# A change to a kernel

A Trainium2 kernel in raw Bass for eight cores. Each change is traced through the code before it is run; then its result is given, and at the end why.

## The inputs

From the reference program:

~~~python
D_MODEL = 1024
BATCH = 4
SEQ = 4096
DEPTH = 2
DEC_BATCH = 32
DEC_SEQ = 32
PAST_LEN = 4096
CHUNK = 64
N_MIXERS = 2
N_ATTN_LAYERS = (DEPTH + 1) // 2
N_GMLP_LAYERS = DEPTH // 2
HEAD_DIM = 64
N_HEADS = D_MODEL // HEAD_DIM
N_KV_HEADS = 4
GQA_GROUP = N_HEADS // N_KV_HEADS
WINDOW = 128
WIN_CHUNKS = WINDOW // CHUNK
QKV_DIM = (N_HEADS + 2 * N_KV_HEADS) * HEAD_DIM
GMLP_CHUNK = 128
GMLP_HALF = 3 * D_MODEL
GMLP_GROUPS = 8
GMLP_GROUP_DIM = GMLP_HALF // GMLP_GROUPS
D_FF = 4 * D_MODEL
PLE_DIM = 256
EPS = 1e-6
NEG_INF = -1e30
kernel_name = 'hybrid_swa_sink_gmlp_stream_step'
def setup_inputs(seed: int = 0) -> dict:
    key = jax.random.key(seed)
    ks = jax.random.split(key, 24)
    f32 = jnp.float32
    nrm = lambda k, shape, scale: jax.random.normal(k, shape, f32) * scale
    win_rows = min(WINDOW, PAST_LEN)
    return {
        'x_prompt': nrm(ks[0], (BATCH, SEQ, D_MODEL), 1.0),
        'x_sample': nrm(ks[1], (DEC_BATCH, DEC_SEQ, D_MODEL), 1.0),
        'p_prompt': nrm(ks[2], (DEPTH, BATCH, SEQ, PLE_DIM), 1.0),
        'p_sample': nrm(ks[3], (DEPTH, DEC_BATCH, DEC_SEQ, PLE_DIM), 1.0),
        'cache_k': nrm(ks[4], (N_ATTN_LAYERS, DEC_BATCH, win_rows, N_KV_HEADS, HEAD_DIM), 1.0),
        'cache_v': nrm(ks[5], (N_ATTN_LAYERS, DEC_BATCH, win_rows, N_KV_HEADS, HEAD_DIM), 1.0),
        'g_mix': 1.0 + nrm(ks[6], (DEPTH, D_MODEL), 0.05),
        'g_ffn': 1.0 + nrm(ks[7], (DEPTH, D_MODEL), 0.05),
        'g_ple': 1.0 + nrm(ks[8], (DEPTH, D_MODEL), 0.05),
        'attn_w_qkv': nrm(ks[9], (N_ATTN_LAYERS, D_MODEL, QKV_DIM), D_MODEL ** -0.5),
        'attn_q_norm': 1.0 + nrm(ks[10], (N_ATTN_LAYERS, HEAD_DIM), 0.05),
        'attn_k_norm': 1.0 + nrm(ks[11], (N_ATTN_LAYERS, HEAD_DIM), 0.05),
        'attn_sinks': nrm(ks[12], (N_ATTN_LAYERS, N_HEADS), 1.0),
        'attn_w_o': nrm(ks[13], (N_ATTN_LAYERS, N_HEADS * HEAD_DIM, D_MODEL), (N_HEADS * HEAD_DIM) ** -0.5),
        'gmlp_w_uv': nrm(ks[14], (N_GMLP_LAYERS, D_MODEL, 2 * GMLP_HALF), D_MODEL ** -0.5),
        'gmlp_v_norm': 1.0 + nrm(ks[15], (N_GMLP_LAYERS, GMLP_HALF), 0.05),
        'gmlp_w_s': nrm(ks[16], (N_GMLP_LAYERS, GMLP_GROUPS, GMLP_CHUNK, GMLP_CHUNK), 0.5 * GMLP_CHUNK ** -0.5),
        'gmlp_b_s': 1.0 + nrm(ks[17], (N_GMLP_LAYERS, GMLP_GROUPS, GMLP_CHUNK), 0.02),
        'gmlp_w_out': nrm(ks[18], (N_GMLP_LAYERS, GMLP_HALF, D_MODEL), GMLP_HALF ** -0.5),
        'ffn_w1': nrm(ks[19], (DEPTH, D_MODEL, D_FF), D_MODEL ** -0.5),
        'ffn_w2': nrm(ks[20], (DEPTH, D_FF, D_MODEL), D_FF ** -0.5),
        'ple_w_proj': nrm(ks[21], (DEPTH, PLE_DIM, D_MODEL), PLE_DIM ** -0.5),
        'ple_w_gate': nrm(ks[22], (DEPTH, D_MODEL, D_MODEL), D_MODEL ** -0.5),
    }
~~~

## The kernel

This version passes the check below. Parts that the changes do not touch are left out, as marked.

~~~python
from contextlib import ExitStack
import numpy as np
import concourse.bass as bass
import concourse.mybir as mybir
from concourse.bass_utils import run_bass_kernel_spmd
F32 = mybir.dt.float32
BF16 = mybir.dt.bfloat16
AF = mybir.ActivationFunctionType
ALU = mybir.AluOpType
AX = mybir.AxisListType
EPS = 1e-6
N_HEADS = 16
SLOPES = [2.0 ** (-8.0 * (h + 1) / N_HEADS) for h in range(N_HEADS)]
NEG = -32768.0
NST = 2
TPS = 8
TP = TPS * 128
TMAX = TP + 128
NTOK = NST * TP + 128
NWB = 6
SLOT = 4096
AW = 73728 // 2
CN_G = 0
CN_QK = 48
CN_QS = 50
CN_SINK = 58
CN_VG = 74
CN_N = 98
GCOL = {"n0": 0, "nh": 0, "gn": 8, "fn0": 16, "fn1": 24, "pn0": 32, "pn1": 40}
def groups_of(st):
    return [(0, 512), (512, 512)] + ([(TP, 128)] if st == NST - 1 else [])
def tiles_of(t0, n):
    return range(t0 // 128, (t0 + n) // 128)
def norm_tail(st, ph, gi):
    out = [("rs", st, ph, gi)]
    if not ph.startswith("fn"):
        out += [("ap", st, ph, gi, c) for c in range(8)]
    return out
def merged(*parts):
    live = [[list(p), float(t), 0.0] for p, t in parts]
    out = []
    while live:
        s = min(live, key=lambda x: x[2] / x[1])
        if not s[0]:
            live.remove(s)
            continue
        steps, cost = s[0].pop(0)
        s[2] += cost
        out += steps
    return out
def flat(bundles):
    return [s for steps, _ in bundles for s in steps]
def qkv_bundles(st, gi, n, halo=False):
    out, wait = [], []
    chunks = [("kp", st, gi, p) for p in range(2)]
    tiles = [0] if halo else list(tiles_of(*groups_of(st)[gi]))
    cost = 8 * max(n, 128)
    for c in chunks:
        out.append(([c + (0,)] + wait + [c + (1,)], cost))
        wait = [("hb",) + c]
    for t in tiles:
        out.append(([("vp", st, gi, t)] + wait, 8 * 256))
        wait = []
    if not halo:
        for c in range(8):
            q = ("qp", st, gi, c)
            out.append(([q + (0,)] + wait + [q + (1,)], cost))
            wait = [("hb",) + q]
    out.append((wait, 0))
    return out
def rest_norm_bundles(st):
    out = []
    todo = ([("nh", "h")] if st == 0 else []) + [("n0", gi) for gi in range(1, len(groups_of(st)))]
    for ph, gi in todo:
        for c in range(8):
            out.append(([("sq", st, ph, gi, c)] + ([("nm", st, ph, gi, c - 1)] if c else []), 1024))
        out.append(([("nm", st, ph, gi, 7)] + norm_tail(st, ph, gi), 0))
    return out
def attn_bundles(st, tiles):
    units = [(t, g) for t in tiles for g in range(4)]
    out = []
    for i in range(len(units) + 3):
        if i < len(units):
            for half in range(2):
                out.append(([("sc", st) + units[i] + (half,)], 1024))
        if 2 <= i < len(units) + 2:
            out.append(([("pv", st) + units[i - 2]], 1024))
        if i >= 3 and units[i - 3][1] == 3:
            out.append(([("tr", st, units[i - 3][0])], 1024))
    return out
def sample_bundles(st):
    out = []
    for g in range(4):
        for kt in range(5):
            out.append(([("ss", st, g, kt)], 1024))
        out.append(([("spv", st, g)], 2560))
    out.append(([("tr", st, TPS)], 1024))
    return out
def wo_bundles(st, gi, n):
    out = []
    for dc in range(8):
        steps = [("wo", st, gi, dc), ("cp", st, "fn0", gi, dc), ("sq", st, "fn0", gi, dc)]
        if dc >= 2:
            steps.append(("nm", st, "fn0", gi, dc - 2))
        out.append((steps, 8 * max(n, 128)))
    out.append(([("nm", st, "fn0", gi, 6), ("nm", st, "fn0", gi, 7)] + norm_tail(st, "fn0", gi), 0))
    return out
def blocks8(kind, st, tag, ph, ng):
    seq = [(dc, gi) for dc in range(6) for gi in range(ng)] + [(dc, gi) for gi in range(ng) for dc in (6, 7)]
    out, wait = [], []
    for dc, gi in seq:
        out.append((kind, st) + tag + (dc, gi))
        out += wait
        if kind == "wx":
            out.append(("cp", st, ph, gi, dc))
        out.append(("sq", st, ph, gi, dc))
        wait = [("nm", st, ph, gi, dc)] + (norm_tail(st, ph, gi) if dc == 7 else [])
    return out, wait
def ffn_steps(st, l, wait):
    ng = len(groups_of(st))
    out = []
    for f in range(32):
        for gi in range(ng):
            out.append(("w1", st, l, f, gi))
            out += wait
            wait = []
    more, wait = blocks8("w2", st, (l,), "pn%d" % l, ng)
    return out + more, wait
def ple_bundles(st, l, gi, n, wait):
    out = []
    for dc in range(8):
        steps = [("pg", st, l, gi, dc)]
        if dc == 1 or (dc == 0 and n < 512):
            steps += wait
            wait = []
        if l == 0 and dc >= 1:
            steps.append(("sq", st, "gn", gi, dc - 1))
        if l == 0 and dc >= 2:
            steps.append(("nm", st, "gn", gi, dc - 2))
        out.append((steps, 10 * max(n, 128)))
    wait = []
    if l == 0:
        wait = [("sq", st, "gn", gi, 7), ("nm", st, "gn", gi, 6), ("nm", st, "gn", gi, 7)] + norm_tail(st, "gn", gi)
    return out, wait
def gmlp_steps(st, wait):
    grp = groups_of(st)
    ng = len(grp)
    out = []
    for gi in range(ng):
        for j in range(2):
            for i, t in enumerate(tiles_of(*grp[gi])):
                out.append(("vv", st, gi, j, t))
                if wait and i == 1:
                    out += wait
                    wait = []
    for j in range(2, 8):
        for gi in range(ng):
            out += [("vv", st, gi, j, t) for t in tiles_of(*grp[gi])]
    out += [("rv", st, gi) for gi in range(ng)]
    queue = []
    for g in range(8):
        for j in range(3):
            for gi in range(ng):
                out.append(("uu", st, g, j, gi))
                queue.append(("sp", st, g, j, gi))
                if len(queue) > 6:
                    out.append(queue.pop(0))
    out += queue
    more, wait = blocks8("wx", st, (), "fn1", ng)
    return out + more, wait
def stage_order(st):
    last = st == NST - 1
    grp = groups_of(st)
    ng = len(grp)
    out = [("begin", st)]
    if st == 0:
        for c in range(8):
            out += [("sq", 0, "n0", 0, c), ("nm", 0, "n0", 0, c)]
        out += norm_tail(0, "n0", 0)
    out += merged((qkv_bundles(st, 0, 512), 65536 + 8192), (rest_norm_bundles(st), 9500 * (ng - 1)))
    if st == 0:
        out += flat(qkv_bundles(0, "h", 128, halo=True))
    rest = [b for gi in range(1, ng) for b in qkv_bundles(st, gi, grp[gi][1])]
    out += merged((attn_bundles(st, range(0, 4)), 58000), (rest, 74000 * (1.25 if last else 1)))
    out += merged((attn_bundles(st, range(4, 8)), 58000), (wo_bundles(st, 0, 512), 33000))
    if not last:
        out.append(("halo", st))
        out += flat(wo_bundles(st, 1, 512))
    else:
        out += merged((sample_bundles(st), 31000), (wo_bundles(st, 1, 512), 33000))
        out += flat(wo_bundles(st, 2, 128))
    steps, wait = ffn_steps(st, 0, [])
    out += steps
    for gi in range(ng):
        bundles, wait = ple_bundles(st, 0, gi, grp[gi][1], wait)
        out += flat(bundles)
    steps, wait = gmlp_steps(st, wait)
    out += steps
    steps, wait = ffn_steps(st, 1, wait)
    out += steps
    for gi in range(ng):
        bundles, wait = ple_bundles(st, 1, gi, grp[gi][1], wait)
        if not last and gi == 1:
            pre = [([("sq", 1, "n0", 0, c)] + ([("nm", 1, "n0", 0, c - 1)] if c else []), 1500) for c in range(8)]
            pre.append(([("nm", 1, "n0", 0, 7)] + norm_tail(1, "n0", 0), 1500))
            out += merged((bundles, 41000), (pre, 24000))
        else:
            out += flat(bundles)
    return out
ORDER = [s for st in range(NST) for s in stage_order(st)]
class Count:
    def __init__(self):
        self.n = 0
        self.at = {}
    def mark(self, key):
        self.n += 1
        self.at[key] = self.n
    def __getitem__(self, key):
        return self.at[key]
WBLOCKS = []
for _st in range(NST):
    WBLOCKS += [("wkv", _st), ("wq0", _st), ("wq1", _st), ("wo0", _st), ("wo1", _st)]
    for _l in range(2):
        if _l == 1:
            WBLOCKS += [("v%d" % j, _st) for j in range(8)]
            WBLOCKS += [("u%d" % j, _st) for j in range(8)]
            WBLOCKS += [("x%d" % j, _st) for j in range(8)]
        WBLOCKS += [("a%d%d" % (_l, j), _st) for j in range(8)]
        WBLOCKS += [("b%d%d" % (_l, j), _st) for j in range(8)]
        WBLOCKS += [("p%d" % _l, _st), ("g%d0" % _l, _st), ("g%d1" % _l, _st)]
WIDX = {b: i for i, b in enumerate(WBLOCKS)}
def weights_of(s):
    k, st = s[0], s[1]
    if k in ("kp", "vp"):
        return ["wkv"]
    if k == "qp":
        return ["wq%d" % (s[3] // 4)]
    if k == "wo":
        return ["wo%d" % (s[3] // 4)]
    if k == "w1":
        return ["a%d%d" % (s[2], s[3] // 4)]
    if k == "w2":
        return ["b%d%d" % (s[2], s[3])]
    if k == "pg":
        return ["p%d" % s[2], "g%d%d" % (s[2], s[4] // 4)]
    if k == "vv":
        return ["v%d" % s[3]]
    if k == "uu":
        return ["u%d" % s[2]]
    if k == "wx":
        return ["x%d" % s[2]]
    return []
BANK = {}
FULL = {}
STAT = Count()
SQ = Count()
SQREL = {}
RS = Count()
AP = Count()
NA = Count()
RH = Count()
AD = Count()
ADREL = {}
HID = Count()
H = Count()
PU = {}
PUREL = {}
PR = Count()
US = Count()
SSQ = Count()
RVD = Count()
RVA = Count()
GN = Count()
VG = Count()
WLAST = {}
def tabulate():
    used = [0] * 8
    filled = [0] * 8
    ring = {}
    def take(key, banks, name=None):
        name = name or tuple(banks)
        i = ring.get(name, 0)
        ring[name] = i + 1
        b = banks[i % len(banks)]
        used[b] += 1
        BANK[key] = (b, used[b])
        if key[0] not in ("rs", "hb"):
            filled[b] += 1
            FULL[key] = filled[b]
    pool = None
    pu = 0
    holder = {}
    for s in ORDER:
        k, st = s[0], s[1]
        if k == "begin":
            pool = [0, 1, 2]
        elif k == "sq":
            SQ.mark(("nm",) + s[1:])
        elif k == "cp":
            NA.mark(s)
        elif k == "nm":
            if s[4] == 0:
                bank = 5 if s[2] == "nh" else 3 if s[2] == "fn0" else 3 + s[3]
                take(("rs",) + s[1:4], [bank])
            STAT.mark(s)
            SQREL[SQ[s]] = STAT.n
        elif k == "rs":
            RS.mark(s)
        elif k == "ap":
            AP.mark(s)
        elif k in ("kp", "qp"):
            if s[4] == 0:
                take(s[:4], pool)
            else:
                SQ.mark(("hb",) + s[:4])
# ... lines 316 to 322 left out
        elif k == "vp":
            take(s, pool)
        elif k == "sc":
            take(s, [4, 5])
# ... lines 327 to 334 left out
        elif k == "ss":
            if s[2] == 0 and s[3] == 0:
                pu = 0
            take(s, [4, 5])
# ... lines 339 to 342 left out
        elif k == "wo":
            take(s, pool)
        elif k == "w1":
            pool = [0, 1, 2, 6, 7]
            take(s, pool)
            AD.mark(s)
            HID.mark(s)
            ADREL[AD.n] = ("hid", s)
        elif k == "w2":
            take(s, pool)
            H.mark(s)
        elif k == "pg":
            take(s + ("p",), pool)
            take(s + ("g",), pool)
            AD.mark(s)
            H.mark(s)
            ADREL[AD.n] = ("h", s)
        elif k == "vv":
            take(s, pool)
            SSQ.mark(s)
        elif k == "rv":
# ... lines 364 to 371 left out
        elif k == "uu":
            take(s, pool)
            US.mark(s)
        elif k == "sp":
            take(s, pool)
            PR.mark(s)
        elif k == "wx":
            take(s, pool)
        job = {"pg": s + ("g",)}.get(k, s[:4] if k in ("kp", "qp") else s)
        for name in weights_of(s):
            WLAST[name, st] = job
tabulate()
UKEY = {n: s[1:] for s, n in US.at.items()}
def build_program():
    nc = bass.Bass("TRN2", target_bir_lowering=False)
    def din(name, shape):
        return nc.dram_tensor(name, list(shape), F32, kind="ExternalInput").ap()
    def dout(name, shape):
        return nc.dram_tensor(name, list(shape), F32, kind="ExternalOutput").ap()
# ... lines 391 to 401 left out
    bsd = din("bsd", [1024])
    cbias = din("cbias", [128, 9, 128])
    w_q = din("w_q", [2, 128, 8, 512])
    w_kv = din("w_kv", [128, 8, 512])
# ... lines 406 to 421 left out
    def sem(name):
        return es.enter_context(nc.semaphore(name))
    def sb(name, shape, dt):
        return es.enter_context(nc.sbuf_tensor(name, list(shape), dt))
    hT = sb("hT", [128, 8, TMAX], F32)
    nT = sb("nT", [128, 8, TMAX], BF16)
    pT = sb("pT", [128, 2, TMAX], BF16)
    sqr = [sb(f"sq{i}", [128, 512], BF16) for i in range(3)]
    adr = [sb(f"ad{i}", [128, 512], F32) for i in range(3)]
    tp = sb("tp", [128, 512], F32)
    tph = [tp[:, 256 * i:256 * i + 256].bitcast(BF16) for i in range(2)]
    rs_t = sb("rstd", [128, TMAX], F32)
    bias4 = sb("bias4", [128, 9, 128], BF16)
    WtT = sb("WtT", [128, 2, 8, 128], BF16)
    bbc = sb("bbc", [128, 1024], F32)
# ... lines 437 to 450 left out
    pb = [es.enter_context(nc.psum_tensor(f"pb{i}", [128, 512], F32)) for i in range(8)]
    def carve(lo, shape, dt):
        n = int(np.prod(shape))
        if dt == F32:
            ap = arena[:, lo // 2:lo // 2 + 2 * n].bitcast(F32)
            assert lo + 4 * n <= 2 * AW
        else:
            ap = arena[:, lo // 2:lo // 2 + n]
            assert lo + 2 * n <= 2 * AW
        if len(shape) == 2:
            ap = ap.rearrange("p (a b) -> p a b", a=shape[0])
        elif len(shape) == 3:
            ap = ap.rearrange("p (a b c) -> p a b c", a=shape[0], b=shape[1])
        return ap
    qT = carve(0, [8, TMAX], BF16)
    kz = carve(18432, [4, TMAX], BF16)
# ... lines 467 to 479 left out
    SLB = 9 * 384 * 2
# ... lines 481 to 509 left out
    kvi = sem("kv_cleared")
    wl = [sem(f"w_loaded{i}") for i in range(NWB)]
    xl = [[sem(f"x_loaded{gi}_{c}") for c in range(8)] for gi in range(3)]
    ys = [[sem(f"y_stored{gi}_{c}") for c in range(8)] for gi in range(2)]
    ys2 = sem("y_stored2")
    xpl = [sem(f"xp_loaded{c}") for c in range(8)]
    cnl = sem("cn_loaded")
    hhl = sem("halo_x_loaded")
    bl = sem("bias_loaded")
    pl = sem("p_loaded")
    wsl = sem("spatial_loaded")
# ... lines 521 to 524 left out
    N_INI = 9
    def span_all(st):
        return TP + (128 if st == NST - 1 else 0)
    P_LOADS = {(0, 0): 16, (0, 1): 32, (1, 0): 48, (1, 1): 64}
    def xcount(st, gi):
        return 16 * (st + 1) if gi < 2 else 16
    def wslot(name, st):
        i = WIDX[name, st]
        return i % NWB, 16 * (i // NWB + 1)
    def wview(name, st, a, b):
        return wring[WIDX[name, st] % NWB][:, 0:a * b].rearrange("p (c f) -> p c f", c=a)
    def hview(s, c):
        _, st, ph, gi = s[:4]
        t0, n = (0, 128) if gi == "h" else groups_of(st)[gi]
        if ph == "nh":
            return hTh[:, c, :]
        if ph == "n0" and st == 1 and gi == 0:
            return xp[:, c, :]
        return hT[:, c, t0:t0 + n]
    def rsview(ph, gi, t0, n):
        return rs_t[:, TP:TP + 128] if ph == "nh" else rs_t[:, t0:t0 + n]
    def span(st, gi):
        return (0, 128) if gi == "h" else groups_of(st)[gi]
    def kjob(st, t, g):
        if t < 0:
            return ("kp", 0, "h", g // 2)
        return ("kp", st, next(i for i, x in enumerate(groups_of(st)) if t in tiles_of(*x)), g // 2)
    def vjob(st, t):
        if t < 0:
            return ("vp", 0, "h", 0)
        return ("vp", st, next(i for i, x in enumerate(groups_of(st)) if t in tiles_of(*x)), t)
    def gi_of(st, t):
        return next(i for i, x in enumerate(groups_of(st)) if t in tiles_of(*x))
    def kv_of(st, t, g):
        if t < 0:
            return khal[:, g, :], vhal[:, g, :]
        return kz[:, g, t * 128:(t + 1) * 128], va[:, t, g, :]
    def pe_program():
        pe = nc.tensor
        seen = set()
        def first(key):
            new = key not in seen
            seen.add(key)
            return new
        def weights(name, st, a, b):
            if first((name, st)):
                slot, value = wslot(name, st)
                pe.wait_ge(wl[slot], value)
            return wview(name, st, a, b)
        def bank(job):
            b, n = BANK[job]
            if n > 1:
                pe.wait_ge(ev[b], n - 1)
            return pb[b], full[b]
        def evicted(job):
            if first(("evicted", job)):
                b, n = BANK[job]
                pe.wait_ge(ev[b], n)
        def normed(st, ph, gi, c):
            if first(("ap", st, ph, gi, c)):
                pe.wait_ge(aps, AP["ap", st, ph, gi, c])
        def copied(st, ph, gi, c):
            if first(("cp", st, ph, gi, c)):
                pe.wait_ge(nas, NA["cp", st, ph, gi, c])
        pe.wait_ge(inis, N_INI)
        for s in ORDER:
            k, st = s[0], s[1]
            if k == "nm":
                _, _, ph, gi, c = s
                n = span(st, gi)[1]
                b, use = BANK["rs", st, ph, gi]
                if c == 0 and use > 1:
                    pe.wait_ge(ev[b], use - 1)
                i = SQ[s]
                pe.wait_ge(sqs, i)
                pe.matmul(pb[b][:, 0:n], ones_d[:], sqr[(i - 1) % 3][:, 0:n], start=(c == 0), stop=(c == 7)).then_inc(stat, 1)
            elif k in ("kp", "qp"):
# ... lines 602 to 610 left out
                for kc in range(4 * half, 4 * half + 4):
                    normed(st, "nh" if gi == "h" else "n0", gi, kc)
                    x = nTh[:, kc, :] if gi == "h" else nT[:, kc, t0:t0 + n]
                    ins = pe.matmul(out[:, 0:n], w[:, kc, f0:f0 + 128], x, start=(kc == 0), stop=(kc == 7))
                if half:
                    ins.then_inc(done, 1)
            elif k == "hb":
# ... lines 618 to 620 left out
                pe.wait_ge(sqs, i)
                pe.matmul(out[:, 0:n], blk1[:], sqr[(i - 1) % 3][:, 0:n], start=True, stop=True).then_inc(stat, 1)
            elif k == "vp":
                _, _, gi, t = s
                w = weights("wkv", st, 8, 512)
                out, done = bank(s)
                for kc in range(8):
                    normed(st, "nh" if gi == "h" else "n0", gi, kc)
                    x = nTh[:, kc, :] if gi == "h" else nT[:, kc, t * 128:(t + 1) * 128]
                    ins = pe.matmul(out[:, 0:256], x, w[:, kc, 256:512], start=(kc == 0), stop=(kc == 7))
                ins.then_inc(done, 1)
            elif k == "sc":
                _, _, t, g, half = s
                if st == 0 and t == 0:
                    if first("bias"):
                        pe.wait_ge(bl, 16)
                if first(("kv", st)):
                    pe.wait_ge(kvi, 3 * (st + 1))
                if t == 0 and st == 1 and first("halo"):
                    pe.wait_ge(halos, 2)
                pbi = 2 if (st == 0 and t == 0) else 0
                out, done = bank(s)
                pe.matmul(out[:], identb[:], bias4[:, pbi:pbi + 2, :].rearrange("p a b -> p (a b)").unsqueeze(1).to_broadcast([128, 2, 256]), start=True, stop=False)
                for hl in range(2):
                    c = (g // 2) * 4 + 2 * half + hl
                    evicted(("qp", st, gi_of(st, t), c))
                    for kt in range(2):
                        if t - 1 + kt >= 0 or st == 0:
                            evicted(kjob(st, t - 1 + kt, g))
                        o = hl * 256 + kt * 128
                        ins = pe.matmul(out[:, o:o + 128], kv_of(st, t - 1 + kt, g)[0], qT[:, c, t * 128:(t + 1) * 128], start=False, stop=(hl == 1 and kt == 1))
                ins.then_inc(done, 1)
            elif k == "pv":
# ... lines 654 to 666 left out
            elif k == "ss":
# ... lines 668 to 675 left out
                bi = 5 + kt if kt < 4 else 4
                pe.matmul(out[:], identb[:], bias4[:, bi, :].unsqueeze(1).to_broadcast([128, 4, 128]), start=True, stop=False)
                for hh in range(4):
                    c = (g // 2) * 4 + hh
# ... lines 680 to 724 left out
            elif k == "w2":
# ... lines 726 to 729 left out
                for f in range(32):
                    if f in (0, 28, 29, 30, 31) and first(("hid", st, l, gi, f)):
                        pe.wait_ge(hids, HID["w1", st, l, f if f else 27, gi])
                    ins = pe.matmul(out[:, 0:n], w[:, f, :], hid[:, f, t0:t0 + n], start=(f == 0), stop=(f == 31))
# ... lines 734 to 766 left out
            elif k == "sp":
# ... lines 768 to 772 left out
                for i, t in enumerate(tiles_of(t0, n)):
                    if first(("gn", st, t)):
                        pe.wait_ge(gns, GN[st, t])
                    ins = pe.matmul(out[:, i * 128:(i + 1) * 128], gvn[g][:, t, j * 128:(j + 1) * 128], WtT[:, 1 if t == TPS else 0, g, :], start=True, stop=True)
                ins.then_inc(done, 1)
            elif k == "wx":
# ... lines 779 to 782 left out
                for f in range(24):
                    if f in (0, 21, 22, 23) and first(("prd", st, gi, f)):
                        j = f if f else 20
                        pe.wait_ge(prs, PR["sp", st, j // 3, j % 3, gi])
                    ins = pe.matmul(out[:, 0:n], w[:, f, :], prd[f // 3][:, f % 3, t0:t0 + n], start=(f == 0), stop=(f == 23))
                ins.then_inc(done, 1)
    def act_program():
        act = nc.scalar
        def square(key, src, n):
            i = SQ[key]
            if i > 3:
                act.wait_ge(stat, SQREL[i - 3])
            act.activation(sqr[(i - 1) % 3][:, 0:n], src, AF.Square).then_inc(sqs, 1)
        def ad_slot(key):
            i = AD[key]
            if i > 3:
                how, of = ADREL[i - 3]
                if how == "job":
                    b, n = BANK[of]
                    act.wait_ge(ev[b], n)
                elif how == "hid":
                    act.wait_ge(hids, HID[of])
                else:
                    act.wait_ge(hs, H[of])
            return adr[(i - 1) % 3]
# ... lines 808 to 810 left out
        for s in ORDER:
            k, st = s[0], s[1]
            if k == "sq":
                _, _, ph, gi, c = s
                t0, n = span(st, gi)
                if ph == "nh":
                    act.wait_ge(hhl, 16)
                elif ph == "n0" and st == 1 and gi == 0:
                    act.wait_ge(xpl[c], 16)
                elif ph == "n0":
                    act.wait_ge(xl[gi][c], xcount(st, gi))
                elif ph == "fn0":
                    b, use = BANK["wo", st, gi, c]
# ... lines 824 to 829 left out
                else:
                    act.wait_ge(hs, H["w2", st, int(ph[2]), c, gi])
                square(("nm",) + s[1:], hview(s, c), n)
            elif k == "cp":
                _, _, ph, gi, c = s
# ... lines 835 to 838 left out
                act.activation(nT[:, c, t0:t0 + n], hT[:, c, t0:t0 + n], AF.Copy, scale=cnt[:, g:g + 1]).then_inc(nas, 1)
            elif k == "rs":
                _, _, ph, gi = s
                t0, n = span(st, gi)
                r = rsview(ph, gi, t0, n)
                b, use = BANK[s]
                act.wait_ge(stat, STAT["nm", st, ph, gi, 7])
                act.activation(r, pb[b][:, 0:n], AF.Ln, bias=epsb[:], scale=1.0).then_inc(ev[b], 1)
                act.wait_ge(ev[b], use)
# ... lines 848 to 862 left out
            elif k == "vp":
                _, _, gi, t = s
                b, use = BANK[s]
                act.wait_ge(full[b], FULL[s])
                if gi != "h" and st == NST - 1 and t >= TPS - 1:
                    act.activation(stg[t - TPS + 1], pb[b][:, 0:256], AF.Copy).then_inc(nvst, 1)
                o = vhal[:, :, 0:64] if gi == "h" else va[:, t, :, 0:64]
                act.activation(o, pb[b][:, 0:256].rearrange("p (g d) -> p g d", g=4), AF.Copy).then_inc(ev[b], 1)
            elif k in ("sc", "ss"):
                b, use = BANK[s]
                slot, half = PU[s]
                if PUREL[s] is not None:
                    pvb, _ = BANK[PUREL[s]]
                    act.wait_ge(full[pvb], FULL[PUREL[s]])
# ... lines 877 to 914 left out
    def dve_program():
# ... lines 916 to 930 left out
        for s in ORDER:
            k, st = s[0], s[1]
            if k == "begin":
# ... lines 934 to 940 left out
                dve.wait_ge(kvi, 3 + 4 * st)
            elif k == "ap":
                _, _, ph, gi, c = s
                t0, n = span(st, gi)
                dve.wait_ge(rss, RS["rs", st, ph, gi])
                o = nTh[:, c, :] if ph == "nh" else nT[:, c, t0:t0 + n]
                g = GCOL[ph] + c
                dve.scalar_tensor_tensor(o, hview(s, c), cnt[:, g:g + 1], rsview(ph, gi, t0, n), ALU.mult, ALU.mult).then_inc(aps, 1)
            elif k == "hb":
# ... lines 950 to 957 left out
                else:
                    if sj == NST - 1 and gi in (1, 2):
                        which, off = (1, 0) if gi == 2 else (0, n - 128)
                        dve.scalar_tensor_tensor(kf32[:, which, p, :], x[:, off:off + 128], cnt[:, CN_QK + 1:CN_QK + 2], r[:, off:off + 128], ALU.mult, ALU.mult).then_inc(kfs, 1)
# ... lines 962 to 982 left out
            elif k == "tr":
# ... lines 984 to 986 left out
                dve.tensor_copy(qT[:, :, t * 128:(t + 1) * 128], pb[b][:].bitcast(BF16).rearrange("p (c q) -> p c q", c=8)).then_inc(ev[b], 1)
            elif k == "halo":
                dve.wait_ge(ev[BANK[kjob(st, TPS - 1, 2)][0]], BANK[kjob(st, TPS - 1, 2)][1])
                dve.tensor_copy(khal[:], kz[:, :, TP - 128:TP]).then_inc(halos, 1)
# ... lines 991 to 1000 left out
            elif k == "w1":
# ... lines 1002 to 1004 left out
                r = adr[(AD[s] - 1) % 3]
                if st == NST - 1 and l == 0 and f == 0:
                    dve.wait_ge(outs, 80)
                if st == NST - 1 and l == 1 and f == 0:
                    dve.wait_ge(gst[0], 64)
                    dve.wait_ge(gst[1], 64)
                if f == 0 and l == 0 and st == 0:
                    dve.wait_ge(setup2, 2)
                dve.wait_ge(ev[b], use)
                dve.tensor_tensor(hid[:, f, t0:t0 + n], r[:, 0:n], r[:, 0:n], ALU.mult).then_inc(hids, 1)
            elif k == "w2":
                _, _, l, dc, gi = s
                t0, n = span(st, gi)
                b, use = BANK[s]
                dve.wait_ge(rss, RS["rs", st, "fn%d" % l, gi])
                dve.wait_ge(full[b], FULL[s])
                if H[s] > 1:
                    dve.wait_ge(hs, H[s] - 1)
                dve.tensor_tensor(tp[:, 0:n], pb[b][:, 0:n], rs_t[:, t0:t0 + n], ALU.mult).then_inc(ev[b], 1)
                dve.wait_ge(ev[b], use)
                dve.tensor_tensor(hT[:, dc, t0:t0 + n], tp[:, 0:n], hT[:, dc, t0:t0 + n], ALU.add).then_inc(hs, 1)
            elif k == "pg":
                _, _, l, gi, dc = s
                t0, n = span(st, gi)
                b, use = BANK[s + ("p",)]
                bg, useg = BANK[s + ("g",)]
                r = adr[(AD[s] - 1) % 3]
                dve.wait_ge(ev[bg], useg)
                dve.tensor_tensor(r[:, 0:n], pb[b][:, 0:n], r[:, 0:n], ALU.mult).then_inc(ev[b], 1)
                dve.wait_ge(ev[b], use)
                dve.tensor_tensor(hT[:, dc, t0:t0 + n], hT[:, dc, t0:t0 + n], r[:, 0:n], ALU.add).then_inc(hs, 1)
            elif k == "vv":
                _, _, gi, j, t = s
                b, use = BANK[s]
                if SSQ[s] > 2:
                    dve.wait_ge(ssqs, SSQ[s] - 2)
                dve.wait_ge(ev[b], use)
                x = gvn[j][:, t, :]
                dve.scalar_tensor_tensor(tph[SSQ[s] % 2][:, 0:384], x, 1.0, x, ALU.mult, ALU.mult, accum_out=ssq_t[:, t * 8 + j:t * 8 + j + 1]).then_inc(ssqs, 1)
            elif k == "rv":
                tl = tiles_of(*span(st, s[2]))
                gi = s[2]
                for t in tl:
                    dve.wait_ge(ssqs, SSQ["vv", st, gi, 7, t])
                    dve.reduce_sum(rsv_t[:, t:t + 1], ssq_t[:, t * 8:(t + 1) * 8], axis=AX.X).then_inc(rvd, 1)
                dve.wait_ge(rva, RVA[s + ("exp",)])
                for t in tl:
                    if t == TPS:
                        for j in range(8):
                            dve.wait_ge(vgl[j % 2], 16 * (j // 2 + 1))
                            dve.scalar_tensor_tensor(vgr[j % 2], gvn[j][:, t, :], rsv_t[:, t:t + 1], vgr[j % 2], ALU.mult, ALU.mult).then_inc(vgs, 1)
                        dve.wait_ge(vgs, 8)
                    v = gvall[:, :, t * 384:(t + 1) * 384]
                    dve.tensor_scalar(v, v, rsv_t[:, t:t + 1], None, ALU.mult).then_inc(gns, 1)
            elif k == "sp":
                _, _, g, j, gi = s
                t0, n = span(st, gi)
                cc = 3 * g + j
                b, use = BANK[s]
                if PR[s] > 2:
                    dve.wait_ge(prs, PR[s] - 2)
                dve.wait_ge(full[b], FULL[s])
                sg = tph[PR[s] % 2]
                i = 32 if gi == 2 else 128
                x = pb[b][:, 0:n].rearrange("p (t i) -> p t i", i=i)
                bias = bbc[:, g * 128:g * 128 + i].unsqueeze(1).to_broadcast([128, n // i, i])
                dve.scalar_tensor_tensor(sg[:, 0:n].rearrange("p (t i) -> p t i", i=i), x, cnt[:, CN_VG + cc:CN_VG + cc + 1], bias, ALU.mult, ALU.add).then_inc(ev[b], 1)
                dve.wait_ge(ev[b], use)
                ub, un = BANK[("uu",) + s[1:]]
                dve.wait_ge(ev[ub], un)
                u = uring[(US[("uu",) + s[1:]] - 1) % 8]
                dve.tensor_tensor(prd[g][:, j, t0:t0 + n], u[:, 0:n], sg[:, 0:n], ALU.mult).then_inc(prs, 1)
    def pool_program():
        pool = nc.gpsimd
        pool.memset(adr[0][:, 0:128], 0.0).then_inc(pinis, 1)
        pool.wait_ge(pinis, 1)
        pool.affine_select(out=adr[0][:, 0:128], in_=adr[0][:, 0:128], pattern=[[-1, 128]], compare_op=ALU.not_equal, fill=1.0, base=0, channel_multiplier=1).then_inc(pinis, 1)
        source = {"wkv": w_kv, "wq0": w_q[0], "wq1": w_q[1], "wo0": w_o[0], "wo1": w_o[1]}
        for j in range(8):
            source.update({"v%d" % j: w_v[j], "u%d" % j: w_u[j], "x%d" % j: w_x[j]})
            for l in range(2):
                source.update({"a%d%d" % (l, j): w_1[l, j], "b%d%d" % (l, j): w_2[l, j]})
        for l in range(2):
            source.update({"p%d" % l: w_p[l], "g%d0" % l: w_g[l, 0], "g%d1" % l: w_g[l, 1]})
        def load_p(st, l):
            n = span_all(st)
            pool.dma_start(out=pT[:, :, 0:n], in_=pTd[l, :, :, st * TP:st * TP + n]).then_inc(pl, 16)
        for i, (name, st) in enumerate(WBLOCKS):
            src = source[name]
            if i >= NWB:
                gone = WBLOCKS[i - NWB]
                b, _ = BANK[WLAST[gone]]
                pool.wait_ge(full[b], FULL[WLAST[gone]])
                if gone == ("g01", 0):
                    load_p(0, 1)
                elif gone == ("g11", 0):
                    load_p(1, 0)
                    pool.dma_start(out=kcz, in_=ckz.rearrange("p b g k -> p b (g k)")).then_inc(kcl, 16)
                    pool.wait_ge(kvi, 7)
                    for b4 in range(4):
                        pool.dma_start(out=vca[:, b4, :, 0:64], in_=cvv[:, b4, :, :]).then_inc(kcl, 16)
                elif gone == ("g01", 1):
                    load_p(1, 1)
            a, f = src.shape[1], src.shape[2]
            pool.dma_start(out=wview(name, st, a, f), in_=src).then_inc(wl[i % NWB], 16)
            if i == NWB - 1:
                pool.dma_start(out=bias4[:], in_=cbias).then_inc(bl, 16)
                load_p(0, 0)
    def sp_program():
        sp = nc.sync
        def load_x(st, gi, c):
            t0, n = groups_of(1)[gi]
            sp.dma_start(out=hT[:, c, t0:t0 + n], in_=xT[:, c, st * TP + t0:st * TP + t0 + n]).then_inc(xl[gi][c], 16)
        sp.dma_start(out=cnt[:], in_=cn).then_inc(cnl, 16)
        for c in range(8):
            load_x(0, 0, c)
        sp.dma_start(out=hTh, in_=xhT).then_inc(hhl, 16)
        for c in range(8):
            load_x(0, 1, c)
        sp.dma_start(out=wsf, in_=wsT.rearrange("s p g i -> p s g i")).then_inc(wsl, 16)
        sp.dma_start(out=trl, in_=trilT).then_inc(wsl, 16)
        sp.dma_start(out=bbc[:], in_=bsd.partition_broadcast(128)).then_inc(wsl, 16)
        sp.dma_start(out=nks0, in_=ck[:, 32:128, :]).then_inc(outs, 16)
        sp.dma_start(out=nvs0, in_=cv[:, 32:128, :]).then_inc(outs, 16)
        for c in range(8):
            load_x(1, 2, c)
        for s in ORDER:
            k, st = s[0], s[1]
            if k == "vp" and s[2] != "h" and st == NST - 1 and s[3] >= TPS - 1:
                i = s[3] - TPS + 1
                sp.wait_ge(nvst, i + 1)
                sp.dma_start(out=nvs1 if i else nvp, in_=stg[i]).then_inc(outs, 16)
            elif k == "hb" and s[1:] == ("kp", NST - 1, 2, 1):
                sp.wait_ge(kfs, 4)
                sp.dma_start(out=nkT, in_=kf32).then_inc(outs, 16)
            elif k == "rv" and s[2] == 2:
                for j in range(10):
                    if j >= 2:
                        sp.wait_ge(vgs, j - 1)
                        sp.dma_start(out=gvs[:, (j - 2) * 384:(j - 1) * 384], in_=vgr[j % 2]).then_inc(gst[j % 2], 16)
                    if j < 8:
                        if j >= 2:
                            sp.wait_ge(gst[j % 2], 16 * (j // 2))
                        else:
                            b, _ = BANK["vv", st, 0, 0, 0]
                            sp.wait_ge(full[b], FULL["vv", st, 0, 0, 0])
                        sp.dma_start(out=vgr[j % 2], in_=vgd[j * 384:(j + 1) * 384].partition_broadcast(128)).then_inc(vgl[j % 2], 16)
            elif k == "w2" and s == ("w2", 0, 1, 7, 1):
                sp.wait_ge(hs, H[s])
                for c in range(8):
                    sp.dma_start(out=xp[:, c, :], in_=xT[:, c, TP:TP + 512]).then_inc(xpl[c], 16)
            elif k == "pg" and s[2] == 1:
                _, _, _, gi, dc = s
                t0, n = span(st, gi)
                sp.wait_ge(hs, H[s])
                sp.dma_start(out=yT[:, dc, st * TP + t0:st * TP + t0 + n], in_=hT[:, dc, t0:t0 + n]).then_inc(ys[gi][dc] if gi < 2 else ys2, 16)
                if st == 0 and dc == 7:
                    for c in range(8):
                        sp.wait_ge(ys[gi][c], 16)
                        load_x(1, gi, c)
        for gi in range(2):
            for c in range(8):
                sp.wait_ge(ys[gi][c], 32)
        sp.wait_ge(ys2, 128)
        sp.wait_ge(outs, 80)
        for i in range(2):
            sp.wait_ge(gst[i], 64)
    sp_program()
    pool_program()
    act_program()
    dve_program()
    pe_program()
    es.close()
    return nc
def _const_inputs(is_second_half):
    kk = np.arange(128)[:, None]
    qq = np.arange(128)[None, :]
    own = np.where((kk // 64) <= (qq // 64), -np.abs(qq - kk), NEG).astype(np.float32)
    prev = np.where((qq < 64) | (kk >= 64), -(qq + 128 - kk), NEG).astype(np.float32)
    prev0 = prev if is_second_half else np.full((128, 128), NEG, np.float32)
    s_own = np.where((kk // 32) == (qq // 32), -np.abs(qq % 32 - kk % 32), NEG).astype(np.float32)
    sc = [np.where((qq // 32) == b, -((qq % 32) + 128 - kk), NEG).astype(np.float32) for b in range(4)]
    cbias = np.stack([prev, own, prev0, own, s_own] + sc, axis=1).astype(np.float32)
    trilT = (np.arange(128)[:, None] <= np.arange(128)[None, :]).astype(np.float32)
    p = np.arange(128)[:, None]
    c = np.arange(8)[None, :]
    h = 4 * (2 * (c // 4) + p // 64) + c % 4
    qscale = (1.0 / (8.0 * np.array(SLOPES, np.float64)[h])).astype(np.float32)
    return np.ascontiguousarray(cbias), trilT, qscale
_PROG = {}
def make_in_maps(inp, n_cores):
    f = lambda a: np.ascontiguousarray(np.asarray(a, dtype=np.float32))
    seq = 4096
    half = seq // 2
    xp = f(inp["x_prompt"]); xs_ = f(inp["x_sample"]); pp = f(inp["p_prompt"]); ps_ = f(inp["p_sample"])
    ckk = f(inp["cache_k"])[0]; cvv = f(inp["cache_v"])[0]
    def kblocks(w, cols):
        k, n = w.shape
        return np.ascontiguousarray(w.reshape(k // 128, 128, n // cols, cols).transpose(2, 1, 0, 3))
    w_qkv = f(inp["attn_w_qkv"])[0]
    hperm = [4 * (2 * (c // 4) + hf) + c % 4 for c in range(8) for hf in range(2)]
    wq = w_qkv[:, :1024].reshape(1024, 16, 64)[:, hperm, :].reshape(1024, 1024)
    w_uv = f(inp["gmlp_w_uv"])[0]
    w1 = f(inp["ffn_w1"]); w2 = f(inp["ffn_w2"]); wg = f(inp["ple_w_gate"]); wp = f(inp["ple_w_proj"])
    w_s = f(inp["gmlp_w_s"])[0]
    wsT = np.zeros((2, 128, 8, 128), np.float32)
    wsT[0] = w_s.transpose(2, 0, 1)
    for b in range(4):
        wsT[1, 32 * b:32 * b + 32, :, 32 * b:32 * b + 32] = w_s[:, 0:32, 0:32].transpose(2, 0, 1)
    cols = lambda v: f(v).reshape(-1, 128).T
    qk = np.stack([np.tile(f(inp["attn_q_norm"])[0], 2), np.tile(f(inp["attn_k_norm"])[0], 2)], 1)
    shared = dict(
        vgd=f(inp["gmlp_v_norm"])[0], wsT=wsT, bsd=f(inp["gmlp_b_s"])[0].reshape(-1),
        w_q=kblocks(wq, 512), w_kv=kblocks(w_qkv[:, 1024:], 512)[0], w_o=kblocks(f(inp["attn_w_o"])[0], 512),
        w_1=np.stack([kblocks(w1[l], 512) for l in range(2)]), w_2=np.stack([kblocks(w2[l], 128) for l in range(2)]),
        w_p=np.stack([kblocks(wp[l], 1024)[0] for l in range(2)]), w_g=np.stack([kblocks(wg[l], 512) for l in range(2)]),
        w_v=kblocks(w_uv[:, 3072:], 384), w_u=kblocks(w_uv[:, :3072], 384), w_x=kblocks(f(inp["gmlp_w_out"])[0], 128),
    )
    tok = lambda a: np.ascontiguousarray(a.reshape(a.shape[0], -1, 128).transpose(2, 1, 0))
    maps = []
    for core in range(n_cores):
# ... lines 1226 to 1244 left out
        m["trilT"] = trilT
        m["cbias"] = cb
        maps.append(m)
    return maps
def assemble(results, n_cores):
# ... lines 1250 to 1274 left out
def kernel(**inputs):
    n_cores = 8
    if "p" not in _PROG:
        _PROG["p"] = build_program()
    nc = _PROG["p"]
    in_maps = make_in_maps(inputs, n_cores)
    res = run_bass_kernel_spmd(nc, in_maps, core_ids=list(range(n_cores)))
    return assemble(res.results, n_cores)
~~~

## The check

Each version is built for the chip and then run in the instruction-level simulator with its race detector on. The run must end, and the outputs must be finite and agree with the reference within bounds. A version can fail by a data race, a semaphore race, a deadlock, NaN or inf, wrong values, a read of memory that it has not written, or a refusal by the build. The simulator fills memory that was never written with NaN and refuses most reads of bytes that still belong to an earlier tile.

## Change 1, to the kernel above

~~~diff
--- before.py
+++ after.py
@@ -177,10 +177,17 @@
         for c in range(8):
             out += [("sq", 0, "n0", 0, c), ("nm", 0, "n0", 0, c)]
         out += norm_tail(0, "n0", 0)
-    out += merged((qkv_bundles(st, 0, 512), 65536 + 8192), (rest_norm_bundles(st), 9500 * (ng - 1)))
+    norms = rest_norm_bundles(st)
     if st == 0:
+        out += merged((qkv_bundles(0, 0, 512), 65536 + 8192), (norms[:9], 8192))
         out += flat(qkv_bundles(0, "h", 128, halo=True))
-    rest = [b for gi in range(1, ng) for b in qkv_bundles(st, gi, grp[gi][1])]
+        norms = norms[9:]
+    else:
+        out += flat(qkv_bundles(st, 0, 512))
+    rest = []
+    for gi in range(1, ng):
+        rest += norms[:9] + qkv_bundles(st, gi, grp[gi][1])
+        norms = norms[9:]
     out += merged((attn_bundles(st, range(0, 4)), 58000), (rest, 74000 * (1.25 if last else 1)))
     out += merged((attn_bundles(st, range(4, 8)), 58000), (wo_bundles(st, 0, 512), 33000))
     if not last:
@@ -198,15 +205,18 @@
     out += steps
     steps, wait = ffn_steps(st, 1, wait)
     out += steps
+    gates = []
     for gi in range(ng):
         bundles, wait = ple_bundles(st, 1, gi, grp[gi][1], wait)
-        if not last and gi == 1:
-            pre = [([("sq", 1, "n0", 0, c)] + ([("nm", 1, "n0", 0, c - 1)] if c else []), 1500) for c in range(8)]
-            pre.append(([("nm", 1, "n0", 0, 7)] + norm_tail(1, "n0", 0), 1500))
-            out += merged((bundles, 41000), (pre, 24000))
-        else:
-            out += flat(bundles)
-    return out
+        gates += [list(steps) for steps, _ in bundles]
+    if not last:
+        for c in range(8):
+            gates[4 + c].append(("sq", 1, "n0", 0, c))
+            gates[6 + c].append(("nm", 1, "n0", 0, c))
+        gates[14].append(("rs", 1, "n0", 0))
+        for c in range(8):
+            gates[14 + c // 4].append(("ap", 1, "n0", 0, c))
+    return out + [s for steps in gates for s in steps]
 ORDER = [s for st in range(NST) for s in stage_order(st)]
 class Count:
     def __init__(self):
@@ -1106,9 +1116,15 @@
                 elif gone == ("g01", 1):
                     load_p(1, 1)
             a, f = src.shape[1], src.shape[2]
+            if i == 0:
+                for c in range(4):
+                    pool.wait_ge(xl[0][c], 16)
+            if i == 3:
+                pool.dma_start(out=bias4[:], in_=cbias).then_inc(bl, 16)
+                for c in range(8):
+                    pool.wait_ge(xl[1][c], 16)
             pool.dma_start(out=wview(name, st, a, f), in_=src).then_inc(wl[i % NWB], 16)
             if i == NWB - 1:
-                pool.dma_start(out=bias4[:], in_=cbias).then_inc(bl, 16)
                 load_p(0, 0)
     def sp_program():
         sp = nc.sync
@@ -1118,9 +1134,13 @@
         sp.dma_start(out=cnt[:], in_=cn).then_inc(cnl, 16)
         for c in range(8):
             load_x(0, 0, c)
+        sp.wait_ge(wl[WIDX["wq0", 0]], 16)
         sp.dma_start(out=hTh, in_=xhT).then_inc(hhl, 16)
+        sp.wait_ge(wl[WIDX["wq1", 0]], 16)
         for c in range(8):
             load_x(0, 1, c)
+        for c in range(8):
+            sp.wait_ge(xl[1][c], 16)
         sp.dma_start(out=wsf, in_=wsT.rearrange("s p g i -> p s g i")).then_inc(wsl, 16)
         sp.dma_start(out=trl, in_=trilT).then_inc(wsl, 16)
         sp.dma_start(out=bbc[:], in_=bsd.partition_broadcast(128)).then_inc(wsl, 16)
~~~

### Trace

1. The diff, hunk by hunk.
   - `stage_order`, head: for stage 0 the "nh" norm stays merged with the first qkv. The "n0" norms of groups 1 and up move into `rest`, which is merged with attention tiles 0 to 3. This touches `sqr`, the norm's PSUM bank, `stat`, `rs_t` and `nT`.
   - `stage_order`, tail: the next stage's group 0 norm is attached to `gates[4]` through `gates[15]`. This touches `xp`, bank 3 and `nT[:, :, 0:512]`.
   - `pool_program`: new waits on `xl[0][0..3]` before block 0 and on `xl[1][0..7]` before block 3. The `bias4` load moves from after block 5 to before block 3.
   - `sp_program`: waits on `wl` of wq0 and wq1 around the halo load, and on `xl[1]` before `wsf`.

2. Pool and SP waits: can the two queues wait on each other? `WBLOCKS` starts wkv 0, wq0 1, wq1 2, wo0 3, so `wl[1]` and `wl[2]` are meant.
   - SP issues `load_x(0, 0, c)` with no wait, so Pool passes its four waits at 16 and issues blocks 0, 1 and 2.
   - SP then passes `wl[1]` at 16, loads `hTh`, passes `wl[2]` at 16 and issues the group 1 loads.
   - Pool at i = 3 waits for those loads, and blocks 1 and 2 are already issued ahead of it. The chain runs one way and closes without a cycle.

3. Can a later increment confuse those waits? The next increment of `wl[1]` is block 7, issued on Pool after the i = 3 wait, which in turn follows SP's wait on `wl[1]`. The next increments of `xl[0][c]` and `xl[1][c]` come from `load_x(1, gi, c)`, behind the `ys` waits at the end of stage 0. That stage needs weights loaded after the Pool waits. Each value of 16 has a single source, and the full 16 is what the Trainium skill's DMA page requires for landed data.

4. The `bias4` load still increments `bl` once and the PE still waits for 16 before its first `sc`. The cast from F32 to BF16 stays on the Pool queue, the only one the DMA page allows for a casting DMA. `wsf` and `trl` merely arrive later behind `wsl`. Some of their consumers are in lines left out, but nothing SP now waits for depends on compute of PE, ACT or DVE.

5. Tail hunk: stage 0 has two groups of eight gate bundles, so `gates` has 16 entries and the largest index, `14 + 7 // 4` = 15, is valid.
   - Squares c sit in bundle 4 + c and `nm` c in 6 + c. Square 3 (bundle 7) needs `nm` 0 (bundle 6) for its slot of three. Square 7 in bundle 11 needs `nm` 4 in bundle 10. Both are earlier.
   - Bank 3 is not in the gates' pool of 0, 1, 2, 6, 7.
   - `ap` writes `nT` columns 0 to 511 after `rs`, which waits for `nm` 7 in bundle 13. By then the PE has passed group 0's gate matmuls, bundles 0 to 7. The PE page says matmuls complete in program order, so this closes.

6. Head hunk, first merge of stage 0: `norms` has 18 bundles, and `norms[:9]` is "nh". It uses bank 5 while the qkv jobs use banks 0, 1, 2 (the bank of `hb` is in lines left out, but this mix was there before). The ACT wait on `hhl` is met by SP after wq0, which needs nothing from the PE. The halo qkv still comes after the "nh" norm.

7. Head hunk, second merge: which bank does the moved norm of group 1 hold? In `tabulate`: `bank = 5 if s[2] == "nh" else 3 if s[2] == "fn0" else 3 + s[3]`. For ("n0", gi = 1) that is 4. Scores use `take(s, [4, 5])`, which alternates 4, 5, 4, 5. Formerly this norm finished before the first score; now both are live in one merged stream. Is a score placed on bank 4 between `nm` 0 and `nm` 7?

8. Run `merged` for stage 0. Each attention bundle adds 1024 / 58000 = 0.01766; each norm bundle but the last adds 1024 / 74000 = 0.01384. A tie goes to attention, listed first.
   - Attention: `sc` (t 0, g 0, half 0), bank 4, A = 0.0177.
   - Rest: sq 0, R = 0.0138.
   - Rest: sq 1, nm 0, bank 4 taken, R = 0.0277.
   - Attention: `sc` (0, 0, 1), bank 5, A = 0.0353.
   - Rest: sq 2, nm 1, R = 0.0415.
   - Attention: `sc` (0, 1, 0), bank 4 again.
   - `nm` 2 through 7 follow later.

   With u uses of bank 4 before, the first score is use u + 1, the norm is u + 2 and the third score is u + 3.

9. Is the third score really blocked by the open norm? `bank(job)` does `pe.wait_ge(ev[b], n - 1)`, so the PE waits for `ev[4]` ≥ u + 2. Increments by then:
   - u from earlier uses, plus one from evicting the first score.
   - The next is the norm's `rs`: `act.activation(r, pb[b][:, 0:n], AF.Ln, ...).then_inc(ev[b], 1)`. It follows `act.wait_ge(stat, STAT["nm", st, ph, gi, 7])`.

   `STAT` of `nm` 7 counts matmuls that stand after the third score in `ORDER`. `pe_program` walks `ORDER` in sequence, so `nm` 2 to 7 cannot be issued past the wait. `ev[4]` stays at u + 1. The ACT also reaches that `rs` only after squares which wait for `stat` through `SQREL`.

10. Could an omitted line release it? Some score eviction lines are left out. However, the use counts, the PE's wait and the sole release of the norm's use are printed. An extra increment would break the `ev[b]` ≥ use numbering that every printed consumer relies on. The cycle is PE `sc` (0, 1, 0) → `ev[4]` → ACT `rs` → `stat` of `nm` 7 → PE.

11. Remaining place: in stage 1 group 1 again uses bank 4 and group 2 uses bank 5, also a score bank. Both norms are now in streams merged with scores, so the same fault threatens there, but stage 0 stops first. The wait prevents an overlapping accumulation in the bank, so no wrong value or bank collision comes ahead of it.

12. Forecast: the new DMA waits and the gate schedule close. The moved norm leaves bank 4 open over a score assigned to the same bank, and the in-order PE waits for an eviction that needs its own later matmuls. This depends on the fixed `ORDER`, not on timing, so a deadlock in stage 0's first attention tile is the expected first failure.

Verdict before the run: it deadlocks (chance of passing: 2 in 100).

### Result

The version deadlocked.

~~~text
DeadlockException: Deadlock detected!
simulate(): machine quiescent with 5 timeline(s) still parked — deadlock:
  Core 0: PE waits for ACT, ACT waits for PE.
  Core 0: PE is stuck at I-8497 (EventSemaphore, just before kernel.py:653): evicted4 (Sem112) is 1 and must be >= 2. ACT I-729 (Activation, kernel.py:891) would add 1, but comes 2 instructions after I-727, where ACT is stuck; 82 more instructions would add to it.
  Core 0: ACT is stuck at I-727 (EventSemaphore, just before kernel.py:891): full4 (Sem104) is 1 and must be >= 2. PE I-8502 (Matmult, kernel.py:661) would add 1, but comes 5 instructions after I-8497, where PE is stuck; 72 more instructions would add to it.
  Core 0: PL is stuck at I-288 (EventSemaphore, just before kernel.py:1126): full1 (Sem101) is 6 and must be >= 8. PE I-8633 (Matmult, kernel.py:640) would add 1, but comes 136 instructions after I-8497, where PE is stuck; 225 more instructions would add to it.
  Core 0: SP is stuck at I-84 (EventSemaphore, just before kernel.py:1175): h_added (Sem123) is 0 and must be >= 48. DVE I-4996 (TensorTensor, kernel.py:1035) would add 1, but comes 418 instructions after I-4578, where DVE is stuck; 159 more instructions would add to it.
  Core 0: DVE is stuck at I-4578 (EventSemaphore, just before kernel.py:987): full6 (Sem106) is 0 and must be >= 1. PE I-8548 (Matmult, kernel.py:675) would add 1, but comes 51 instructions after I-8497, where PE is stuck; 237 more instructions would add to it.
~~~

## Trying a fix

Steps 7 to 9 found this: evicted4 is 1, the third use needs 2, and ACT waits for full4 at 2 before reaching the norm's `rs`. Repair: every "n0" norm takes bank 3, already proven beside attention by "fn0"; this also mends step 11's stage 1 groups.

~~~diff
--- before.py
+++ after.py
@@ -311,5 +311,5 @@
         elif k == "nm":
             if s[4] == 0:
-                bank = 5 if s[2] == "nh" else 3 if s[2] == "fn0" else 3 + s[3]
+                bank = 5 if s[2] == "nh" else 3 if s[2] in ("n0", "fn0") else 3 + s[3]
                 take(("rs",) + s[1:4], [bank])
             STAT.mark(s)
~~~

In the streams merged with attention, scores keep banks 4 and 5 to themselves, so no score waits for an open norm. Inside `rest` each norm ends before its group's qkv begins, so an `hb` use of bank 3 would not interleave. The numbering follows `BANK`. The risk is a left-out user of bank 3 in attention, which the earlier "fn0" merge makes unlikely, or a later fault in stage 1 that the deadlock hid. Chance of passing: 88 in 100.

The patched version passed the check.

The run confirms that moving the "n0" norms to bank 3 removes the deadlock in stage 0 and that stage 1 runs through too; the patched version was not run on a chip. The patch cures the fault: scores no longer share a bank with an open "n0" norm. It keeps the merge with attention and every other hunk, and gives up only separate banks for successive "n0" groups. That no left-out attention job takes bank 3 was inferred from the "fn0" merge; the run shows only that no use of bank 3 fails in this order. The ACT's wait for full4, which the try credits to steps 7 to 9, is in the message and not in those steps. No hunk was tested alone.

## Why change 1 failed

The rule comes from the code: each `take` gives a bank's next use, and `bank(job)` makes the PE wait for `ev[b]` to reach `n - 1`, so an earlier use must be released before the next one starts. Before the change every "n0" norm of a stage was finished by the end of that stage's first qkv merge, ahead of its first score, which kept the shared bank safe.

The waits are real instructions in fixed order, and the Trainium skill's hang page names unsatisfiable semaphore waits as a hang cause, so a chip would hang too (not run).

The trace in hindsight. The cause was reached. Steps 7 to 9 decided it: bank 4 for the norm, the merge order, and the wait for u + 2. One sentence of step 9 is false: in ACT's order the next increment of `ev[4]` is not the norm's `rs` but I-729 at kernel.py:891, which stands behind the full4 wait of the parked score; the `rs` comes later. In the numbering of the bank's uses the norm is still the use that the PE waits for, so the conclusion holds.

Step 10's loop through `rs` and `nm` 7 is a true dependency, but ACT parks earlier than that. The result bears out step 10's claim that no left-out eviction frees the PE.

Step 11's stage 1 threat was never run as a fault; in the patched version those norms are off the score banks. Steps 2 to 5 are supported by the patched version passing with those hunks kept.

To carry over. When a multi-matmul accumulation moves into a stream merged with other jobs, list every job on its PSUM bank and check that none is placed between its first matmul and the release its own last matmul allows.
